# A change to a kernel

A Trainium2 kernel in raw Bass. Each change is traced through the code before it is run; then its result is given, and at the end why.

## The inputs

From the reference program:

~~~python
D_MODEL = 2048
BATCH = 1
SEQ = 256
DEPTH = 2
N_A = DEPTH // 2
N_B = DEPTH - N_A
EXPAND = 2
D_INNER = EXPAND * D_MODEL
SSM_HEAD_DIM = 64
N_SSM_HEADS = D_INNER // SSM_HEAD_DIM
D_STATE = 128
N_GROUPS = 8
HEADS_PER_GROUP = N_SSM_HEADS // N_GROUPS
CONV_W = 4
CONV_DIM = D_INNER + 2 * N_GROUPS * D_STATE
IN_DIM = D_INNER + CONV_DIM + N_SSM_HEADS
CHUNK = 128
DIFF_HEAD_DIM = 64
N_DIFF_HEADS = D_MODEL // (2 * DIFF_HEAD_DIM)
Q_BLOCK = 128
NUM_BUCKETS = 32
MAX_DISTANCE = 128
D_FF = 4 * D_MODEL
NORM_EPS = 1e-6
kernel_name = "yoco_mamba2_diffattn_block"
~~~

The reference program's inputs, by name, type and shape:

~~~text
x: float32 [1, 256, 2048]
a_in_proj: float32 [1, 2048, 10304]
a_conv_w: float32 [1, 4, 6144]
a_conv_b: float32 [1, 6144]
a_dt_bias: float32 [1, 64]
a_A_log: float32 [1, 64]
a_D: float32 [1, 64]
a_gate_norm_w: float32 [1, 4096]
a_out_proj: float32 [1, 4096, 2048]
kv_norm_w: float32 [2048]
w_k: float32 [2048, 2048]
w_v: float32 [2048, 2048]
rel_bias: float32 [32, 16]
b_w_q: float32 [1, 2048, 2048]
b_lambda_q1: float32 [1, 64]
b_lambda_k1: float32 [1, 64]
b_lambda_q2: float32 [1, 64]
b_lambda_k2: float32 [1, 64]
b_subln_w: float32 [1, 128]
b_out_proj: float32 [1, 2048, 2048]
norm_pre_mix: float32 [2, 2048]
norm_post_mix: float32 [2, 2048]
norm_pre_mlp: float32 [2, 2048]
norm_post_mlp: float32 [2, 2048]
mlp_w1: float32 [2, 2048, 8192]
mlp_w2: float32 [2, 8192, 2048]
~~~

## The kernel

This version passes the check below. Parts that the changes do not touch are left out, as marked.

~~~python
from contextlib import ExitStack
import numpy as np
import concourse.bass as bass
from concourse import mybir
F32 = mybir.dt.float32
F32R = mybir.dt.float32r
I32 = mybir.dt.int32
BF16 = mybir.dt.bfloat16
ALU = mybir.AluOpType
ACT = mybir.ActivationFunctionType
AX = mybir.AxisListType.X
P = 128
D = 2048
S = 256
MT = S // P
DI = 2 * D
G = 8
R = 8
# ... lines 19 to 31 left out
BLK = 512
KT = D // P
NT = D // BLK
# ... lines 35 to 39 left out
LEAD = 4
SLAB = 1024
SMALL_LOADS = 9
RING = 4
UNIT = 512
X_PHASE, KV_PHASE, B_PHASE = 32, 32, (0, 0)
SLOT = SLAB + UNIT // 4
SHIFT = {"v": KV_PHASE // 4}
MLP_TURNS = ((4, 7), (5, 5), (6, 6), (7, 7), (4, 4), (5, 5), (6, 6), (7, 7))
TURN_BANKS = (((3, 3), (4, 4), (5, 5), (6, 6), (2, 2), (7, 7), (3, 3), (4, 4)), MLP_TURNS,
              ((5, 7), (6, 6), (2, 2), (7, 7), (5, 5), (6, 6), (2, 2), (7, 7)), MLP_TURNS)
# ... lines 51 to 58 stand in the diff
AWAKE, FIRST_AWAKE = 30, 16
H_STEPS = MT * len(H_PIECES)
Y_SUMS = MT * NT + 1
SEED_BITS, SEED_SLOPE, SEED_PLUS = 0x5F1FFFF9, 0.703952253, 2.38924456
CUBIC = 0.375 ** 0.5
def bucket_bounds():
    exact = BUCKETS // 2
    n = np.arange(S)
    large = exact + (np.log(np.maximum(n, 1).astype(np.float32) / exact)
                     / np.float32(np.log(MAX_DISTANCE / exact)) * (BUCKETS - exact)).astype(np.int32)
# ... lines 69 to 79 left out
class Slab:
    def __init__(self, n, number):
        self.n = number
        self.raw, self.split = n % RING, n % LEAD
        self.used = number + 1
        self.arrived = 16 * (n // RING + 1)
class Phase:
    def __init__(self, slabs, blocks, before, per_block=1):
# ... lines 88 to 94 left out
    def slab(self, k, t=0, per=0):
        if per == 0 and k >= self.slabs:
            return self.next.slab(k - self.slabs) if self.next else None
        assert per % LEAD == 0 and per % RING == 0
        n = self.first + k
        slab = Slab(n, n + t * per)
        slab.arrived += t * (16 * per // RING)
        return slab
    def features(self, b):
        return self.ready0 + self.per_block * (b + 1)
def shift_ahead(order, k):
    return SHIFT.get(order[k + LEAD][0], 0) if k + LEAD < len(order) else 0
# ... lines 107 to 110 left out
class Tally:
    def __init__(self, engine, sem):
        self.engine, self.sem, self.base, self.k, self.at = engine, sem, 0, 0, 0
    def mark(self, ins):
        ins.then_inc(self.sem, 1)
        self.k += 1
    def wait(self, back=0):
        self.engine.wait_ge(self.sem, self.at + self.k - back)
    def enter(self, t, per):
        self.base, self.k = self.base + self.k, 0
# ... lines 121 to 123 left out
        self.base, self.k = self.base + per * trips, 0
# ... lines 125 to 127 left out
def piece(n):
    return slice(n * D // PIECES, (n + 1) * D // PIECES)
def build(nc, w, out):
    mix = Phase(1 + 20 + 7 * 28 + 8, G, None)
    mlp0 = Phase(8 + 7 * 32 + 24, FF // BLK, mix)
    att = Phase(4 * 24 + 4 * 8, QG, mlp0, per_block=HG)
    mlp1 = Phase(8 + 7 * 32 + 24, FF // BLK, att)
    in_proj, out_proj = w["a_in_proj"][0], w["a_out_proj"][0]
    w_q, w_k, w_v, o_proj = w["b_w_q"][0], w["w_k"], w["w_v"], w["b_out_proj"][0]
# ... lines 137 to 143 stand in the diff
    MLP_FIRST = [(u, i) for i in range(3) for u in ("up", "next")] + units(("up", 8))[3:] + units(("next", 8))[3:]
    MLP_BODY = units(("acc0", 8), ("up0", 8), ("acc1", 8), ("up1", 8))
    MLP_LAST = units(("acc0", 8), ("acc1", 8))
    UP_BLOCK = {"up": 0, "next": 1, "up0": 2, "up1": 3}
    RS_SPREAD, RS_USED = ("next", 3), ("next", 4)
    MLP_X_TURNS = {("up", 0): 1, ("next", 0): 2, ("next", 1): 3, ("up", 2): 4, ("next", 2): 5, ("up", 3): 6, ("up", 4): 7}
    ATT_XK = {("q", 0): 1, ("q", 1): 2, ("q", 2): 3, ("q", 3): 4, ("q", 4): 5, ("q", 5): 6, ("q", 6): 7}
    ATT_X_TURNS = {("q", 0): 1, ("k", 0): 2, ("k", 1): 3, ("k", 2): 4, ("k", 3): 5, ("k", 4): 6, ("k", 5): 7}
    QKV = (("q", 8), ("k", 8), ("v", 8))
# ... lines 153 to 162 left out
    BANKS_OF = {mix: MIX_OUT_BANKS, mlp0: MLP_OUT_BANKS, att: OUT_BANKS, mlp1: MLP_OUT_BANKS}
    LAST_BANKS = {mix: (5, 6, 7), mlp0: (6, 7, 0), att: (5, 6, 7), mlp1: (6, 7, 0)}
# ... lines 165 to 167 left out
    with ctx:
# ... lines 169 to 179 left out
        def sem(name):
            return ctx.enter_context(nc.semaphore(name))
# ... lines 182 to 184 left out
        whi, wlo = halves("whl", [P, LEAD, SLOT], 0)
        xhi, xlo = halves("xhl", [P, KT, S], X_PHASE)
# ... lines 187 to 190 left out
        ident = sb("ident", [P, P])
        ones = sb("ones", [P, P])
        rs_row = sb("rs_row", [P, S])
        par = sb("par", [P, 4 * P])
        subw = sb("subw", [P, 1])
        diag = sb("diag", [P, MT, P])
# ... lines 197 to 199 left out
        sum_y, sum_h, rsy, rsh, ssg, rsg, rsa, rs_x, rs_h, rs_a, rs_k = (
# ... lines 201 to 203 left out
        ps = ctx.enter_context(nc.psum_tensor("ps", [P, 8, BLK], F32))
# ... lines 205 to 254 left out
        att_t = mb("att_t", [P, S + P])
        ob = mb("ob", [P, HG, MT, P])
        ssa = mb("ssa", [P, HG, MT])
        nmax = [mb(f"nmax{i}", [P, 4]) for i in range(2)]
        psum_ = [mb(f"psums{i}", [P, 4]) for i in range(2)]
        rinv = mb("rinv", [P, 4])
        mem.close()
        cum_dram = nc.dram_tensor("cum_scratch", [NH, S], F32, kind="Internal").ap()
        bias_dram = nc.dram_tensor("bias_scratch", [HEADS, P + S], F32, kind="Internal").ap()
        raw_in = [sem(f"raw_in{i}") for i in range(RING)]
# ... lines 265 to 271 stand in the diff
            sem("postw_in"), sem("cum_out"), sem("cumb_in"), sem("bias_out"), sem("tab_in"))
        y_zeroed, acc_added, part_done, part_added = sem("y_zeroed"), sem("acc_added"), sem("part_done"), sem("part_added")
        xt_first, x_first_hi, x_first_lo = sem("xt_first"), sem("x_first_hi"), sem("x_first_lo")
        y_sq, yw_ready, h_new, h_sq, rms_ready = sem("y_sq"), sem("yw_ready"), sem("h_new"), sem("h_sq"), sem("rms_ready")
        rows_cleared = sem("rows_cleared")
        xt_done, x_hi, x_lo = sem("xt_done"), sem("x_hi"), sem("x_lo")
        b_hi, h_ready, u_ready, u_low = sem("b_hi"), sem("h_ready"), sem("u_ready"), sem("u_low")
        xk_hi, xk_lo, rs_spread, rs_row_ready = sem("xk_hi"), sem("xk_lo"), sem("rs_spread"), sem("rs_row_ready")
        dve_chain, act_chain, pool_chain = sem("dve_chain"), sem("act_chain"), sem("pool_chain")
        dt_rows = sem("dt_rows")
        dt_done, dt_v, dt_e, dt_l, da_ready, cum_done, cum_ready = (
            sem("dt_done"), sem("dt_v"), sem("dt_e"), sem("dt_l"), sem("da_ready"), sem("cum_done"), sem("cum_ready"))
        cumt_done, cumt_ready, expd_ready = sem("cumt_done"), sem("cumt_ready"), sem("expd_ready")
        cpar_ready, gcum_ready = sem("cpar_ready"), sem("gcum_ready")
        pre_ready, conv_done, silu_done = sem("pre_ready"), sem("conv_done"), sem("silu_done")
        seg_done, decay_done = sem("seg_done"), sem("decay_done")
        spread_done, xs_ready, pool_ready, cb_ready, mt_ready = (
            sem("spread_done"), sem("xs_ready"), sem("pool_ready"), sem("cb_ready"), sem("mt_ready"))
        state_done, state_ready, y_done, zs_ready = (
            sem("state_done"), sem("state_ready"), sem("y_done"), sem("zs_ready"))
        gated, g_sq, g_added, g_summed, sums_read, ecb_ready = (
            sem("gated"), sem("g_sq"), sem("g_added"), sem("g_summed"), sem("sums_read"), sem("ecb_ready"))
        q_copied, k_copied, v_copied = sem("q_copied"), sem("k_copied"), sem("v_copied")
        lg_done, lg_ready, ex_ready, at_ready, at_t, at_copied = (
            sem("lg_done"), sem("lg_ready"), sem("ex_ready"), sem("at_ready"), sem("at_t"), sem("at_copied"))
        o_done, o_sq, o_ready, ot_done = sem("o_done"), sem("o_sq"), sem("o_ready"), sem("ot_done")
        lam_ready, lam_e, subw_ready = sem("lam_ready"), sem("lam_e"), sem("subw_ready")
        end_diag, end_done, end_h, end_copied, stored = (
            sem("end_diag"), sem("end_done"), sem("end_h"), sem("end_copied"), sem("stored"))
        block = ctx.enter_context(nc.Block())
        @block.sync
        def _(sp):
            def load(s, src, tiles):
                free = sp.lower_val(s.n + 1 - RING if isinstance(s.n, int) else sp.snap(s.n + 1 - RING))
                dst = raw[:, s.raw, :].rearrange("p (t n) -> p t n", t=tiles)
                dma = sp.dma_start(dst, src.rearrange("(t p) n -> p t n", p=P))
                if above(s.n, RING - 1):
                    dma.wait_op(lo_ready, free, "sem-ge")
                dma.then_inc(raw_in[s.raw], 16)
            def tile(mat, row, rows, col, cols):
                return mat[bass.ds(row, rows), bass.ds(col, cols)]
# ... lines 313 to 323 left out
            def rows(dst, lo, vec):
                n = vec.shape[0] // P
                sp.dma_start(dst[lo:lo + n, :], vec.rearrange("(r c) -> r c", c=P)).then_inc(small_in, 16)
# ... lines 327 to 329 left out
            for k, (unit, i) in enumerate(MIX_FIRST):
                mix_load(mix.slab(k), unit, i, 0)
                if k == LEAD - 1:
# ... lines 333 to 378 left out
            for nt in range(NT):
                cols = slice(nt * BLK, (nt + 1) * BLK)
                for t, ready in enumerate((end_h, end_copied)):
                    sp.wait_ge(ready, nt + 1)
                    sp.dma_start(out[0, t * P:(t + 1) * P, cols], h[:, t, cols]).then_inc(stored, 16)
            sp.wait_ge(stored, 16 * MT * NT)
        @block.gpsimd
        def _(pool):
# ... lines 387 to 395 left out
            g_.affine_select(out=causal[:, :], in_=causal[:, :], compare_op=ALU.is_ge, fill=0.0, base=0,
                             pattern=[[1, P]], channel_multiplier=-1).then_inc(consts_ready, 1)
# ... lines 398 to 407 left out
            for b in range(BUCKETS):
                lo, hi = P + bounds[b], P + bounds[b + 1]
# ... lines 410 to 413 left out
            def zero_y(r):
                pool.wait_ge(x_lo, KT // 2 * (r + 1))
# ... lines 416 to 426 left out
            def group(g):
# ... lines 428 to 462 left out
                g_.tensor_tensor(out=yg[:, :, :], in0=conv[:, 0:4, :], in1=column_bcast(dcol[:, bass.ds(g * 4, 4)], S),
                                 op=ALU.mult).then_inc(pool_ready, 1)
            pool.wait_ge(par_ready, 2)
# ... lines 466 to 490 left out
        def _(act):
            chain = Tally(act, act_chain)
            sc = nc.scalar
            def split(s, lo=0):
                act.wait_ge(raw_in[s.raw], s.arrived)
                if above(s.n, LEAD - 1):
                    act.wait_ge(slab_used, s.n - LEAD + 1)
                sc.activation(whi[:, s.split, lo:lo + SLAB], raw[:, s.raw, :], ACT.Copy).then_inc(hi_ready, 1)
            def square_sum(slot, src, dst, done):
                sc.activation(junk[:, slot, 0:src.shape[-1]], src, ACT.Square, accum_out=dst).then_inc(done, 1)
# ... lines 501 to 506 left out
            def x_tile(r, i, j, dst, col):
                k = 2 * i + j
                return sc.activation(dst[:, k, :], ps[:, TURN_BANKS[r][i][j], j * S:(j + 1) * S], ACT.Copy,
                                     scale=par[:, col + k:col + k + 1])
# ... lines 511 to 514 left out
            def x_halves(r, tiles, col):
                for i in tiles:
                    x_half(r, i, xhi, col, x_hi)
            def xk_half(i):
                act.wait_ge(x_lo, KT + i + 1)
                x_tile(2, i, 0, khi, 64)
                x_tile(2, i, 1, khi, 64).then_inc(xk_hi, 1)
            def x_first(r, col):
                act.wait_ge(xt_first, r)
                x_tile(r, 0, 0, xhi, col).then_inc(x_first_hi, 1)
                act.wait_ge(xt_done, KT // 2 * r + 1)
                x_tile(r, 0, 1, xhi, col).then_inc(x_hi, 1)
            def spread_rs(r):
                act.wait_ge(rs_spread, r)
                sc.activation(rs_row[:, :], ps[:, SPREAD_BANK[r], 0:S], ACT.Copy).then_inc(rs_row_ready, 1)
            def output_norm(ph, r, i):
# ... lines 531 to 537 left out
                for n, (t, lo, hi) in enumerate(LAST_PARTS):
# ... lines 539 to 542 left out
                    sc.activation(junk[:, MT + t, lo:hi], y[:, t, (NT - 1) * BLK + lo:(NT - 1) * BLK + hi], ACT.Square,
                                  accum_out=ssy[:, t, NT - 1 + n // 2:NT + n // 2]).then_inc(y_sq, 1)
            def block_hi(dst):
                for f in range(4):
                    last = sc.activation(dst[:, f, :], yg[:, f, :], ACT.Copy, scale=gpar[:, f:f + 1])
                last.then_inc(b_hi, 1)
            act.wait_ge(rows_cleared, 1)
            act.dma_start(par_rows[0:32, 0, :], w["norm_pre_mix"].rearrange("l (r c) -> (l r) c", c=P)).then_inc(norm_in, 16)
            for p in range(PIECES):
                act.wait_ge(x_in[p], 16)
                if p >= 2:
                    act.wait_ge(h_sq, MT * (p - 1))
                for t in range(MT):
                    square_sum(MT * (p % 2) + t, h[:, t, piece(p)], ssh[:, t, p:p + 1], h_sq)
# ... lines 557 to 591 stand in the diff
                    act.wait_ge(cum_ready, 1)
                    sc.activation(todend[:, :], todend[:, :], ACT.Exp).then_inc(expd_ready, 1)
                    act.wait_ge(lam_ready, 1)
                    sc.activation(neglam[:, 2:4], neglam[:, 0:2], ACT.Exp).then_inc(lam_e, 1)
            def mix_step(first, g, unit, i):
                z_first = first or is_last(g, G)
                group = g + 1 if unit == "acc" else g
                last_group = is_last(g, G)
                if first:
                    first_step(unit, i)
                if ((unit, i) == ("xs", 1) and not first) or ((unit, i) == ("acc", 1) and last_group):
                    act.wait_ge(gated, group)
                    sc.activation(zs[:, :, :], yg[:, :, :], ACT.Square).then_inc(g_sq, 1)
                if ((unit, i) == ("xs", 2) and not first) or ((unit, i) == ("acc", 2) and last_group):
                    block_hi(last_b[0] if unit == "acc" else bhi[0])
                if (unit, i) == ("xs", 7):
                    if not first:
                        act.wait_ge(silu_done, 2 * g)
                    for b in range(2):
                        sc.activation(pre[:, 2 * b:2 * b + 2, TAPS - 1:], ps[:, b, :].rearrange("p (f s) -> p f s", f=2),
                                      ACT.Copy).then_inc(pre_ready, 1)
                if (unit, i) == ("bc", 3):
                    sc.activation(pre[:, 4:6, TAPS - 1:], ps[:, 2, :].rearrange("p (f s) -> p f s", f=2),
                                  ACT.Copy).then_inc(pre_ready, 1)
                    act.wait_ge(conv_done, 2 * g + 1)
                    for f in range(4):
                        last = sc.activation(conv[:, f, :], conv[:, f, :], ACT.Silu, bias=cpar[:, TAPS, f:f + 1])
                    last.then_inc(silu_done, 1)
                if (unit, i) == SILU_BC[z_first]:
                    act.wait_ge(conv_done, 2 * g + 2)
                    for f in range(4, 6):
                        last = sc.activation(conv[:, f, :], conv[:, f, :], ACT.Silu, bias=cpar[:, TAPS, f:f + 1])
                    last.then_inc(silu_done, 1)
                if (unit, i) == DECAY[z_first]:
                    act.wait_ge(seg_done, g + 1)
                    for c in range(MT):
                        sc.activation(m[:, c, :, :], m[:, c, :, :], ACT.Exp).then_inc(decay_done, 1)
                    for half in range(2):
                        rows = slice(half * PD, (half + 1) * PD)
                        last = sc.activation(ecb[rows, :, :], cumb[rows, half::2, P:], ACT.Exp)
                    last.then_inc(ecb_ready, 1)
                if (unit, i) == SPREAD[z_first]:
                    act.wait_ge(spread_done, 2 * g + 1)
                    for c in range(MT):
                        last = sc.activation(xs[:, c, :], ps[:, c, :], ACT.Copy)
                    last.then_inc(xs_ready, 1)
                if (unit, i) == STATE[z_first]:
                    act.wait_ge(state_done, g + 1)
                    sc.activation(state[:, :], ps[:, 7, :], ACT.Copy).then_inc(state_ready, 1)
                if (unit, i) == ("z", 7):
                    sc.activation(zs[:, :, :].rearrange("p (b f) s -> p b (f s)", b=2), ps[:, 3:5, :], ACT.Silu).then_inc(zs_ready, 1)
            def steps(ph, first_k, order, body, t=0, per=0, urgent=False, early=None):
                for k, (unit, i) in enumerate(order):
                    ahead = ph.slab(first_k + k + LEAD, t, per)
                    if early:
                        early(unit, i, ph.slab(first_k + k, t, per))
                    if urgent and k >= len(order) - 2:
                        body(unit, i)
                        if ahead:
                            split(ahead, shift_ahead(order, k))
                        continue
                    if ahead:
                        split(ahead, shift_ahead(order, k))
                        act.wait_ge(hi_ready, ahead.used)
                    else:
                        act.wait_ge(slab_used, ph.slab(first_k + k).used)
                    body(unit, i)
            steps(mix, 0, MIX_FIRST, lambda u, i: mix_step(True, 0, u, i))
# ... lines 660 to 663 left out
            def mlp(ph, r, col):
                x_first(r, col)
                h_squares(r, 0)
                def low_sums(unit, i, s, b):
                    if i == 7 and unit in UP_BLOCK:
                        act.wait_ge(slab_used, s.used)
                        act.wait_ge(h_ready, ph.features(b + UP_BLOCK[unit] - 1))
                        sc.activation(relu[:, :, :].rearrange("p n (f s) -> p (n f) s", f=2), ps[:, 0:4, S:],
                                      ACT.Copy).then_inc(u_low, 1)
# ... lines 673 to 696 left out
            def attend(j, p, plan=USUAL_PLAN):
                for i in range(HG):
# ... lines 699 to 707 left out
                    if j == plan.turn_weights[i]:
                        act.wait_ge(at_t, n + 1)
                        sc.activation(att_t[:, :], ps[:, plan.weights_bank, 0:S + P], ACT.Copy).then_inc(at_copied, 1)
# ... lines 711 to 714 left out
                    if j == plan.turn_out[i]:
                        act.wait_ge(ot_done, n + 1)
                        sc.activation(att_b[p][0][:, i, :], ps[:, plan.turned_banks[i], 0:S], ACT.Copy, scale=subw[:, :]).then_inc(b_hi, 1)
            def att_step(first, g, unit, i):
# ... lines 719 to 726 left out
                if (unit, i) == ("k", 7 if first else 0):
                    sc.activation(qt[:, :, :].rearrange("p f s -> p (f s)"), ps[:, 0:2, :].rearrange("p b n -> p (b n)"),
                                  ACT.Copy).then_inc(q_copied, 1)
# ... lines 730 to 746 left out
            for nt in range(NT):
                act.wait_ge(end_done, nt + 1)
                sc.activation(h[:, 1, nt * BLK:(nt + 1) * BLK], ps[:, END_BANKS[nt], :], ACT.Copy).then_inc(end_copied, 1)
        @block.vector
        def _(dve):
            chain = Tally(dve, dve_chain)
            ve = nc.vector
            def split(s, lo=0):
                dve.wait_ge(hi_ready, s.n + 1)
                ve.tensor_tensor(out=wlo[:, s.split, lo:lo + SLAB], in0=raw[:, s.raw, :],
                                 in1=whi[:, s.split, lo:lo + SLAB].bitcast(F32),
                                 op=ALU.subtract).then_inc(lo_ready, 1)
# ... lines 759 to 783 left out
            def diagonal(rs, done):
                for t in range(MT):
                    ve.tensor_scalar(diag[:, t, :], ident[:, :], rs[:, t:t + 1], None, ALU.mult).then_inc(done, 1)
            def steps(ph, first_k, order, body, t=0, per=0, urgent=False, early=None, late=None):
                for k, (unit, i) in enumerate(order):
# ... lines 789 to 791 left out
                    if urgent and k == len(order) - 3:
                        dve.wait_ge(slab_used, ph.slab(first_k + k).used)
# ... lines 794 to 805 left out
                    if ahead:
                        split(ahead, shift_ahead(order, k))
                        dve.wait_ge(lo_ready, ahead.used)
                    else:
                        dve.wait_ge(slab_used, ph.slab(first_k + k).used)
                    body(unit, i)
            def add_output(ph, b, i, banks=OUT_BANKS):
# ... lines 813 to 815 left out
                cols = y[:, :, nt * BLK:(nt + 1) * BLK]
# ... lines 817 to 823 left out
                ve.tensor_tensor(out=cols, in0=cols, in1=ps[:, bank:bank + 2, :], op=ALU.add).then_inc(acc_added, 1)
# ... lines 825 to 833 left out
            def x_halves(r, tiles, col):
                for i in tiles:
                    dve.wait_ge(x_hi, KT // 2 * r + i + 1)
                    x_tile(r, i, 0, xhi, xlo, col)
                    x_tile(r, i, 1, xhi, xlo, col).then_inc(x_lo, 1)
# ... lines 839 to 843 left out
            def weigh_y(r, nt, halves=range(MT)):
                dve.wait_ge(postw_in, 16 * (r + 1))
                dve.wait_ge(y_sq, Y_SUMS * (r + 1) if nt == NT - 1 else Y_SUMS * r + MT * (nt + 1))
                cols = slice(nt * BLK, (nt + 1) * BLK)
# ... lines 848 to 852 left out
            def last_output(ph, r, i):
# ... lines 854 to 856 left out
                for n, (t, lo, hi) in enumerate(LAST_PARTS):
                    if n < 2:
                        dve.wait_ge(part_done, 2 * r + n + 1)
                    else:
                        dve.wait_ge(slab_used, ph.slab(ph.slabs - 1).used)
                    cols, total = y[:, t, (NT - 1) * BLK + lo:(NT - 1) * BLK + hi], ps[:, LAST_BANKS[ph][n], lo:hi]
                    if ph is mix:
                        ins = ve.scalar_tensor_tensor(out=cols, in0=total, scalar=rsg[:, t:t + 1], in1=cols,
                                                      op0=ALU.mult, op1=ALU.add)
                    else:
                        ins = ve.tensor_tensor(out=cols, in0=cols, in1=total, op=ALU.add)
# ... lines 868 to 871 left out
            def residual(r, n):
                lo, hi = H_PIECES[n]
                dve.wait_ge(yw_ready, NT * r + lo // BLK + 1)
                for t in range(MT):
                    ve.scalar_tensor_tensor(out=h[:, t, lo:hi], in0=y[:, t, lo:hi], scalar=rsy[:, t:t + 1],
                                            in1=h[:, t, lo:hi], op0=ALU.mult, op1=ALU.add).then_inc(h_new, 1)
# ... lines 878 to 882 left out
            def boundary(r, ph, col):
# ... lines 884 to 887 left out
                x_tile(r + 1, 0, 0, xhi, xlo, col).then_inc(x_first_lo, 1)
                dve.wait_ge(x_hi, KT // 2 * (r + 1) + 1)
                x_tile(r + 1, 0, 1, xhi, xlo, col).then_inc(x_lo, 1)
                residual(r, 2)
                if ph is att:
                    xk_halves((0,))
                    split(ph.slab(2))
                    residual(r, 3)
                    x_halves(r + 1, (1,), col)
                    split(ph.slab(3))
                    xk_halves((1,))
                    return
                split(ph.slab(2))
                residual(r, 3)
                x_halves(r + 1, (1,), col)
                weigh_y(r, 2, (1,))
                split(ph.slab(3))
            def last_norm(r):
                y_factor(r, 3)
                ve.tensor_scalar(diag[:, 1, :], ident[:, :], rsy[:, 1:2], None, ALU.mult).then_inc(end_diag, 1)
                for nt in range(NT):
                    if nt == 2:
                        weigh_y(r, 3, (1,))
                    cols = slice(nt * BLK, (nt + 1) * BLK)
                    ve.scalar_tensor_tensor(out=h[:, 0, cols], in0=y[:, 0, cols], scalar=rsy[:, 0:1], in1=h[:, 0, cols],
                                            op0=ALU.mult, op1=ALU.add).then_inc(end_h, 1)
            def block_lo(hi, lo):
                for f in range(4):
                    last = ve.scalar_tensor_tensor(out=lo[:, f, :], in0=yg[:, f, :], scalar=gpar[:, f:f + 1],
                                                   in1=hi[:, f, :].bitcast(F32), op0=ALU.mult, op1=ALU.subtract)
                last.then_inc(h_ready, 1)
            def gate_factor(g):
                dve.wait_ge(g_summed, g)
                ve.tensor_copy(ssg, ps[:, 7, 0:MT]).then_inc(sums_read, 1)
                dve.wait_ge(sums_read, g)
                inverse_rms(rsg, ssg, BLK, 1e-5)
# ... lines 924 to 932 stand in the diff
                x_halves(0, (k,), 0)
            def lambdas():
                dve.wait_ge(lam_in, 64)
                for i in range(2):
                    link(ve.tensor_tensor(out=lamv[:, 2 * i, :], in0=lamv[:, 2 * i, :], in1=lamv[:, 2 * i + 1, :], op=ALU.mult))
                    last = ve.reduce_sum(neglam[:, i:i + 1], lamv[:, 2 * i, :], AX)
                last.then_inc(lam_ready, 1)
            def time_steps():
                dve.wait_ge(heads_in, 48)
# ... lines 942 to 944 left out
                link(ve.tensor_scalar(tmp[:, 0, :, :], dt[:, :, :], -1.0, None, ALU.mult))
                ve.tensor_tensor(out=tmp[:, 0, :, :], in0=tmp[:, 0, :, :], in1=dt[:, :, :], op=ALU.max).then_inc(dt_v, 1)
                link(ve.tensor_scalar(dt[:, :, :], dt[:, :, :], 0.0, None, ALU.max))
                for half in range(2):
                    rows = slice(half * PD, (half + 1) * PD)
# ... lines 950 to 957 left out
                link(ve.tensor_tensor(out=da[:, :, :], in0=da[:, :, :], in1=tmp[:, 1, :, :], op=ALU.mult))
                dve.wait_ge(dt_e, 2)
                link(ve.tensor_tensor(out=tmp[:, 3, :, :], in0=tmp[:, 3, :, :], in1=tmp[:, 0, :, :], op=ALU.add))
                link(ve.tensor_tensor(out=tmp[:, 3, :, :], in0=tmp[:, 3, :, :], in1=da[:, :, :], op=ALU.mult))
                link(ve.tensor_tensor(out=dt[:, :, :], in0=dt[:, :, :], in1=tmp[:, 3, :, :], op=ALU.add))
                ve.scalar_tensor_tensor(out=da[:, :, :], in0=dt[:, :, :], scalar=-1.0,
                                        in1=hd[:, 1, :].unsqueeze(1).to_broadcast([P, MT, NH]),
                                        op0=ALU.mult, op1=ALU.mult).then_inc(da_ready, 1)
            def dt_out(unit, i):
                if unit == "dt":
                    dve.wait_ge(slab_used, mix.slab(5).used)
                    ve.tensor_copy(cumt[:, :], ps[0:NH, 7, 0:S]).then_inc(dt_rows, 1)
            def first_step(unit, i):
                if unit == "xs" and i < 2:
                    x_halves(0, (4 + i,), 0)
                if (unit, i) == ("xs", 2):
                    x_halves(0, (6, 7), 0)
# ... lines 975 to 992 left out
            def convolve(first, g, unit):
                lo, hi = (0, 4) if unit == "xs" else (4, 6)
# ... lines 995 to 1001 left out
                for tap in range(1, TAPS):
                    for f in range(lo, hi):
                        chain.wait(back=hi - lo - 1)
# ... lines 1005 to 1011 left out
            def mix_step(first, g, unit, i):
# ... lines 1013 to 1048 left out
                if (unit, i) == ("z", 7):
# ... lines 1050 to 1060 left out
                    ve.tensor_tensor(out=yg[:, :, :], in0=yg[:, :, :], in1=zs[:, :, :], op=ALU.mult).then_inc(gated, 1)
# ... lines 1062 to 1072 left out
            def mlp(ph, r, col):
                def unit_sums(which, b):
# ... lines 1075 to 1078 left out
                    for n in range(2):
                        sums = relu[:, n, :] if above(b, 1) else ps[:, UP_BANKS[which][n], :]
                        ve.scalar_tensor_tensor(out=relu[:, n, :].rearrange("p (f s) -> p f s", f=2),
                                                in0=sums.rearrange("p (f s) -> p f s", f=2), scalar=0.0,
                                                in1=rs_row[:, :].unsqueeze(1).to_broadcast([P, 2, S]),
                                                op0=ALU.max, op1=ALU.mult).then_inc(u_ready, 1)
# ... lines 1085 to 1134 left out
            def attend(j, p, plan=USUAL_PLAN):
                for i in range(HG):
# ... lines 1137 to 1166 left out
                    if j == plan.out[i]:
                        dve.wait_ge(o_sq, 2 * n + 2)
                        inverse_rms(rsa, ssa[:, i, :], P, 1e-5)
                        for c in range(MT):
                            ve.tensor_scalar(ob[:, i, c, :], ps[:, plan.out_bank, c * P:(c + 1) * P], rsa[:, c:c + 1], None,
                                             ALU.mult).then_inc(o_ready, 1)
# ... lines 1173 to 1177 left out
            def att_step(first, g, unit, i):
# ... lines 1179 to 1195 left out
                if (unit, i) == ("k", 7):
                    if first:
                        dve.wait_ge(rs_row_ready, 2)
                    ve.tensor_tensor(out=kt_[:, :, :], in0=ps[:, 3:5, :].rearrange("p b (f s) -> p (b f) s", f=2),
                                     in1=rs_row[:, :].unsqueeze(1).to_broadcast([P, HG, S]), op=ALU.mult).then_inc(k_copied, 1)
# ... lines 1201 to 1217 left out
        def _(pe):
            te = nc.tensor
# ... lines 1220 to 1224 left out
            def slot(s, tiles, lo=0):
                return [t[:, s.split, lo:lo + SLAB].rearrange("p (t n) -> p t n", t=tiles) for t in (whi, wlo)]
            def feature_major(s, i, banks, x, tiles=2, cols=BLK, half=0, last_i=7):
                pe.wait_ge(lo_ready, s.n + 1)
                wh, wl = slot(s, tiles)
                for f in range(cols // P):
                    for j in range(tiles):
                        k = i * tiles + j
                        dst = ps[:, banks[f // 2], (f % 2 + half) * S:(f % 2 + half + 1) * S]
                        c = slice(f * P, (f + 1) * P)
                        last = three(dst, (wh[:, j, c], wl[:, j, c]), (x[0][:, k, :], x[1][:, k, :]),
                                     start=(k == 0 and f % 2 + half == 0), stop=(i == last_i and j == tiles - 1))
                last.then_inc(slab_used, 1)
            def feature_major_wide(s, i):
                pe.wait_ge(lo_ready, s.n + 1)
                wh, wl = slot(s, 2)
                for f in range(4):
                    for j in range(2):
                        k = 2 * i + j
                        c = slice(f * P, (f + 1) * P)
                        te.matmul(ps[:, f, :].rearrange("p (q n) -> p q n", q=2), wh[:, j, c], xboth[:, :, k, :], start=k == 0,
                                  stop=False, skip_group_check=True)
                        last = te.matmul(ps[:, f, 0:S], wl[:, j, c], xhi[:, k, :], start=False, stop=k == KT - 1,
                                         skip_group_check=True)
                last.then_inc(slab_used, 1)
            def token_major(s, i, slabs, bank, x, tiles=2, cols=BLK, lo=0):
                pe.wait_ge(lo_ready, s.n + 1)
                wh, wl = slot(s, tiles, lo)
                for t in range(MT):
                    for j in range(tiles):
                        k = i * tiles + j
                        c = slice(t * P, (t + 1) * P)
                        if cols == BLK:
                            dst, start = ps[:, bank + t, :], k == 0
                        else:
                            dst, start = ps[:, bank, t * cols:(t + 1) * cols], k == 0 and t == 0
                        last = three(dst, (x[0][:, k, c], x[1][:, k, c]), (wh[:, j, :], wl[:, j, :]),
                                     start=start, stop=(i == slabs - 1 and j == tiles - 1))
                last.then_inc(slab_used, 1)
            def last_slabs(ph, s, i, x):
                pe.wait_ge(lo_ready, s.n + 1)
                wh, wl = slot(s, 2)
                for n, (t, lo, hi) in enumerate(LAST_PARTS):
                    for j in range(2):
                        c = slice(t * P, (t + 1) * P)
                        last = three(ps[:, LAST_BANKS[ph][n], lo:hi], (x[0][:, 2 * i + j, c], x[1][:, 2 * i + j, c]),
                                     (wh[:, j, lo:hi], wl[:, j, lo:hi]), start=i + j == 0, stop=i + j == 2)
                    if i == 1 and n < 2:
                        last.then_inc(part_done, 1)
                last.then_inc(slab_used, 1)
            def head_major(s):
                pe.wait_ge(lo_ready, s.n + 1)
                wh, wl = slot(s, KT)
                for k in range(KT):
                    last = three(ps[0:NH, 7, 0:S], (wh[:, k, :], wl[:, k, :]), (xhi[:, k, :], xlo[:, k, :]),
                                 start=k == 0, stop=k == KT - 1)
                last.then_inc(slab_used, 1)
            def turn_dt():
                pe.wait_ge(dt_rows, 1)
                for c in range(MT):
                    last = te.transpose(ps[:, 7, c * NH:(c + 1) * NH], cumt[:, c * P:(c + 1) * P], ident[0:NH, 0:NH])
                last.then_inc(dt_done, 1)
            def output(ph, s, i, b, block, banks=OUT_BANKS, ends=False):
                nt = i // 2
                if i == 0:
                    pe.wait_ge(h_ready, ph.features(b))
                a = 4 * (ph.block0 + b) + nt
                if i % 2 == 0 and ph is not mix and (nt >= 2 or ph in (mlp0, mlp1) or is_last(b, ph.blocks) or (ph is att and b == 2)):
                    pe.wait_ge(acc_added, a - 1)
                if ends and nt == NT - 1:
# ... lines 1295 to 1310 stand in the diff
                if r == 2 and i >= 3:
                    pe.wait_ge(xk_lo, max(i - 3, 1))
                for j in range(2):
                    k = 2 * i + j
                    for t in range(MT):
                        pe.wait_ge(h_new, H_STEPS * (r - 1) + MT * H_PIECE[i][j] + (t + 1 if i == 0 else MT))
                        last = te.transpose(ps[:, TURN_BANKS[r][i][j], j * S + t * P:j * S + (t + 1) * P], h[:, t, k * P:(k + 1) * P],
                                            ident[:, :])
                    if (i, j) == (0, 0):
                        last.then_inc(xt_first, 1)
                last.then_inc(xt_done, 1)
            def first_slab(r, s):
                transpose_x(r, 0)
                pe.wait_ge(lo_ready, s.n + 1)
                wh, wl = slot(s, 2)
                outs = [ps[:, f // 2, f % 2 * S:(f % 2 + 1) * S] for f in range(4)]
                cols = [slice(f * P, (f + 1) * P) for f in range(4)]
                pe.wait_ge(x_first_hi, r)
                for f in range(4):
                    te.matmul(outs[f], wh[:, 0, cols[f]], xhi[:, 0, :], start=f % 2 == 0, stop=False, skip_group_check=True)
                    te.matmul(outs[f], wl[:, 0, cols[f]], xhi[:, 0, :], start=False, stop=False, skip_group_check=True)
                pe.wait_ge(x_first_lo, r)
                for f in range(4):
                    te.matmul(outs[f], wh[:, 0, cols[f]], xlo[:, 0, :], start=False, stop=False, skip_group_check=True)
                pe.wait_ge(x_lo, KT // 2 * r + 1)
                for f in range(4):
                    last = three(outs[f], (wh[:, 1, cols[f]], wl[:, 1, cols[f]]), (xhi[:, 1, :], xlo[:, 1, :]), start=False, stop=False)
                last.then_inc(slab_used, 1)
            def keep_awake(times=AWAKE, bank=AWAKE_BANK):
                for n in range(times):
                    te.transpose(ps[:, bank, (n % 4) * P:(n % 4 + 1) * P], ident[:, :], ident[:, :])
            def spread_rs(r):
                pe.wait_ge(rms_ready, MT * r)
                for t in range(MT):
                    last = te.matmul(ps[:, SPREAD_BANK[r], t * P:(t + 1) * P], ones[:, :], diag[:, t, :], start=True, stop=True,
                                     skip_group_check=True)
                last.then_inc(rs_spread, 1)
            x, xk = (xhi, xlo), (khi, klo)
            pe.wait_ge(consts_ready, 1)
            pe.wait_ge(norm_in, 16)
            te.transpose(ps[:, 2, 0:32], par_rows[0:32, 0, :], ident[0:32, 0:32]).then_inc(par_t, 1)
            pe.wait_ge(h_sq, MT * (PIECES - 1))
            keep_awake(FIRST_AWAKE, 0)
            def turn_rows():
                pe.wait_ge(small_in, 16 * SMALL_LOADS)
                for i in range(4):
                    last = te.transpose(ps[:, 2, i * P:(i + 1) * P], par_rows[:, i, :], ident[:, :])
                last.then_inc(par_t, 1)
            def spread(g):
                pe.wait_ge(silu_done, 2 * g + 2)
                for c in range(MT):
                    for f in range(4):
                        last = te.transpose(ps[:, c, f * P:(f + 1) * P], conv[:, f, c * P:(c + 1) * P], ident[:, :])
                last.then_inc(spread_done, 1)
                te.transpose(ps[:, 2, 0:P], conv[:, 4, 0:P], ident[:, :])
                for c in range(MT):
                    cs = slice(c * P, (c + 1) * P)
                    last = te.matmul(ps[:, 2, (c + 1) * P:(c + 2) * P], conv[:, 4, cs], conv[:, 5, cs],
                                     start=True, stop=True, skip_group_check=True)
                last.then_inc(spread_done, 1)
            def mix_step(first, g, unit, i, s):
# ... lines 1372 to 1376 left out
                if unit == "bc":
                    if i == 0 and first:
                        pe.wait_ge(par_ready, 2)
# ... lines 1380 to 1386 left out
                if unit == "acc":
# ... lines 1388 to 1399 left out
                    output(mix, s, i, g - 1, (bhi[0], blo[0]), MIX_LAST_BANKS if last_group else MIX_OUT_BANKS)
# ... lines 1401 to 1409 left out
                if first and (unit, i) == ("bc", 1):
                    pe.wait_ge(cum_ready, 1)
                    for c in range(MT):
                        last = te.transpose(ps[0:NH, 7, c * P:(c + 1) * P], cum[:, c, :], ident[:, :])
# ... lines 1414 to 1418 left out
                if (unit, i) == STATE[z_first]:
# ... lines 1420 to 1423 left out
                    te.matmul(ps[:, 7, :], bt[:, :], xe[:, :], start=True, stop=True).then_inc(state_done, 1)
                if (unit, i) == ("z", 7):
                    if not first:
                        pe.wait_ge(acc_added, 4 * added)
                    for c in range(MT):
                        pe.wait_ge(mt_ready, 2 * g + c + 1)
                        for r in range(R):
                            col = (r // 2 % 2) * S + c * P
                            te.matmul(ps[r % 2 * PD:(r % 2 + 1) * PD, 5 + r // 4, col:col + P], xd[:, c, r * PD:(r + 1) * PD],
                                      m[:, c, r, :], start=True, stop=True, skip_group_check=True)
                    pe.wait_ge(state_ready, g + 1)
                    for f in range(4):
                        last = te.matmul(ps[:, 2, f * P:(f + 1) * P], state[:, f * P:(f + 1) * P], conv[:, 5, P:],
                                         start=True, stop=True, skip_group_check=True)
                    last.then_inc(y_done, 1)
            def decays():
                pe.wait_ge(da_ready, 1)
                for c in range(MT):
                    te.matmul(ps[:, 7, c * NH:(c + 1) * NH], causal[:, :], da[:, c, :], start=True, stop=True,
                              skip_group_check=True)
                te.matmul(ps[:, 7, 2 * NH:3 * NH], ones[:, :], da[:, 0, :], start=True, stop=True,
                          skip_group_check=True).then_inc(cum_done, 1)
            def sum_squares(g):
                pe.wait_ge(g_added, g)
                for c in range(MT):
                    last = te.matmul(ps[:, 7, c:c + 1], zs[:, 0, c * P:(c + 1) * P], ones[:, 0:1], start=True, stop=True,
                                     skip_group_check=True)
# ... lines 1451 to 1457 stand in the diff
                    continue
                if unit == "xs":
                    pe.wait_ge(x_lo, i + 1)
                mix_step(True, 0, unit, i, mix.slab(k))
            with pe.Fori(0, G - 2) as t:
                for k, (unit, i) in enumerate(MIX_BODY):
                    mix_step(False, t + 1, unit, i, mix.slab(21 + k, t, 28))
            for k, (unit, i) in enumerate(MIX_LAST):
                mix_step(False, G - 1, unit, i, mix.slab(189 + k))
            for k, (unit, i) in enumerate(ACC):
                if i % 2 == 0:
                    pe.wait_ge(acc_added, 4 * (G - 1) + (2 if i == 6 else i // 2 - 2))
                output(mix, mix.slab(217 + k), i, G - 1, last_b, MIX_OUT_BANKS, ends=True)
            keep_awake()
            def mlp(ph, r):
# ... lines 1473 to 1484 left out
                for k, (unit, i) in enumerate(MLP_FIRST):
                    if k == 0:
                        first_slab(r, ph.slab(0))
                    else:
                        if unit == "up":
                            pe.wait_ge(x_lo, KT // 2 * r + i + 1)
# ... lines 1491 to 1502 left out
            def attend(j, p, plan=USUAL_PLAN):
                for i in range(HG):
                    n = HG * p + i
                    if j == plan.logits[i]:
                        if i > 0:
                            pe.wait_ge(lg_ready, n)
                        for c in range(2):
                            cs = slice(c * DH, (c + 1) * DH)
                            te.matmul(ps[:, 2 + 5 * c, 0:S], qt[cs, i, P:], kt_[cs, i, :], start=True, stop=True,
                                      skip_group_check=True)
                            last = te.matmul(ps[:, 2 + 5 * c, S:S + P], qt[cs, i, 0:P], kt_[cs, i, 0:P], start=True,
                                             stop=True, skip_group_check=True)
                        last.then_inc(lg_done, 1)
                    if j == plan.out[i]:
# ... lines 1517 to 1519 left out
                        te.matmul(ps[:, plan.out_bank, P:2 * P], att_t[:, 0:P], v[:, 0, i * P:(i + 1) * P], start=True, stop=False,
                                  skip_group_check=True)
                        te.matmul(ps[:, plan.out_bank, P:2 * P], att_t[:, P:2 * P], v[:, 1, i * P:(i + 1) * P], start=False, stop=True,
                                  skip_group_check=True)
                        te.matmul(ps[:, plan.out_bank, 0:P], att_t[:, 2 * P:], v[:, 0, i * P:(i + 1) * P], start=True, stop=True,
                                  skip_group_check=True).then_inc(o_done, 1)
# ... lines 1526 to 1567 left out
            for k, (unit, i) in enumerate(ATT[0]):
                if k == 0:
                    first_slab(2, att.slab(0))
                else:
                    if unit == "q":
                        pe.wait_ge(x_lo, KT + i + 1)
# ... lines 1574 to 1592 left out
            for nt, (dst, cols) in enumerate(blocks):
                pe.wait_ge(yw_ready, 3 * NT + nt + 1)
                te.matmul(dst, diag[:, 1, :], y[:, 1, cols], start=False, stop=True, skip_group_check=True).then_inc(end_done, 1)
# ... lines 1596 to 1611 left out
~~~

## The check

Each version is built for the chip and then run in the instruction-level simulator with its race detector on. The run must end, and the outputs must be finite and agree with the reference within bounds. A version can fail by a data race, a semaphore race, a deadlock, NaN or inf, wrong values, a read of memory that it has not written, or a refusal by the build. The simulator fills memory that was never written with NaN and refuses most reads of bytes that still belong to an earlier tile. The race detector takes semaphore waits and drains, with what follows from them, as order. Queue order serves between TensorE's matmuls and transposes, except in the row-tile case below; on another engine it does not order a compute instruction's write after an earlier compute instruction's read, whatever the distance. It also counts as data races, when nothing orders them, two engines on one PSUM bank and 32-partition quadrant, reads included; two matmuls from different row tiles of one tiling mode into one bank and quadrant; and two Pool instructions in which different Q7 cores both read or both write the same 16 partitions, the cores being counted from each operand's start partition. A wait on an engine's compute instruction covers its earlier compute instructions. Most reads of SBUF or PSUM bytes last written under another tensor's name are refused, padding included.

## Change 1, to the kernel above

~~~diff
--- before.py
+++ after.py
@@ -51,8 +51,6 @@
 SPREAD_BANK = (None, 6, 2, 6)
 AWAKE_BANK = 2
 END_BANKS = (1, 2, 3, 4)
-X_PIECES = ((0, 256), (256, 512), (512, 1024), (1024, 1536), (1536, 2048))
-X_PIECE = (0, 1, 2, 2, 3, 3, 4, 4)
 H_PIECES = ((0, 128), (128, 256), (256, 512), (512, 1024), (1024, 1536), (1536, 2048))
 H_PIECE = ((0, 1), (2, 2), (3, 3), (3, 3), (4, 4), (4, 4), (5, 5), (5, 5))
 LAST_PARTS = ((0, 0, 512), (1, 0, 256), (1, 256, 512))
@@ -137,7 +135,7 @@
     def units(*names):
         return [(n, i) for n, c in names for i in range(c)]
     MIX_FIRST = units(("xs", 5)) + units(("dt", 1)) + units(("xs", 8))[5:] + units(("bc", 4), ("z", 8))
-    FIRST_TURNS = {0: (0, 1), 1: (2, 3), 2: (4,), 3: (5,), 4: (6, 7)}
+    FIRST_TURNS = {0: (0, 1, 2), 1: (3,), 2: (4,), 3: (5,), 4: (6, 7)}
     MIX_BODY = units(("xs", 8), ("bc", 4), ("acc", 8), ("z", 8))
     MIX_LAST = units(("xs", 8), ("bc", 4), ("z", 8), ("acc", 8))
     ACC = units(("acc", 8))
@@ -265,7 +263,7 @@
         hi_ready, lo_ready, slab_used = sem("hi_ready"), sem("lo_ready"), sem("slab_used")
         consts_ready, small_in, norm_in = sem("consts_ready"), sem("small_in"), sem("norm_in")
         x_in = [sem(f"x_in{n}") for n in range(PIECES)]
-        x_scaled = [sem(f"x_scaled{n}") for n in range(len(X_PIECES))]
+        x_factor = sem("x_factor")
         heads_in, rel_in, lam_in = sem("heads_in"), sem("rel_in"), sem("lam_in")
         par_t, par_ready = sem("par_t"), sem("par_ready")
         postw_in, cum_out, cumb_in, bias_out, tab_in = (
@@ -557,35 +555,23 @@
             act.wait_ge(par_t, 1)
             sc.activation(par[:, 0:32], ps[:, 2, 0:32], ACT.Copy).then_inc(par_ready, 1)
             act.wait_ge(par_ready, 1)
-            def scale_x(n):
-                lo, hi = X_PIECES[n]
-                act.wait_ge(x_scaled[0], MT)
-                for t in range(MT):
-                    sc.activation(y[:, t, lo:hi], h[:, t, lo:hi], ACT.Copy, scale=rsh[:, t:t + 1]).then_inc(x_scaled[n], 1)
-            split(mix.slab(0))
-            scale_x(1)
-            x_halves(0, (0,), 0)
-            split(mix.slab(1))
-            x_halves(0, (1,), 0)
-            for k in (2, 3):
-                scale_x(k)
+            for k in range(LEAD):
                 split(mix.slab(k))
                 x_halves(0, (k,), 0)
-            scale_x(4)
             def first_step(unit, i):
                 if unit == "xs" and i < 2:
                     x_halves(0, (4 + i,), 0)
                 if (unit, i) == ("xs", 2):
                     x_halves(0, (6, 7), 0)
                 if (unit, i) == ("xs", 5):
+                    act.wait_ge(par_t, 2)
+                    sc.activation(par[:, 32:], ps[:, 2, 32:], ACT.Copy).then_inc(par_ready, 1)
                     act.wait_ge(dt_v, 1)
                     sc.activation(tmp[:, 1, :, :], tmp[:, 0, :, :], ACT.Exp, scale=-1.0)
                     sc.activation(hd[:, 1, :], hd[:, 1, :], ACT.Exp).then_inc(dt_e, 1)
                     act.wait_ge(dt_l, 1)
                     sc.activation(tmp[:, 3, :, :], tmp[:, 2, :, :], ACT.Ln).then_inc(dt_e, 1)
                 if (unit, i) == ("xs", 6):
-                    act.wait_ge(par_t, 2)
-                    sc.activation(par[:, 32:], ps[:, 2, 32:], ACT.Copy).then_inc(par_ready, 1)
                     act.wait_ge(par_ready, 2)
                     sc.mul(subw[:, :], par[:, 112:113], 1.0 - LAMBDA_INIT).then_inc(subw_ready, 1)
                 if (unit, i) == ("bc", 1):
@@ -924,9 +910,7 @@
             ve.memset(par_rows[:, :, :], 0.0).then_inc(rows_cleared, 1)
             chain.mark(ve.memset(ssy[:, 0, NT:], 0.0))
             inverse_rms_of_h(0)
-            for t in range(MT):
-                lo, hi = X_PIECES[0]
-                ve.tensor_scalar(y[:, t, lo:hi], h[:, t, lo:hi], rsh[:, t:t + 1], None, ALU.mult).then_inc(x_scaled[0], 1)
+            diagonal(rsh, x_factor)
             dve.wait_ge(par_ready, 1)
             for k in range(LEAD):
                 split(mix.slab(k))
@@ -1295,16 +1279,33 @@
                     last_slabs(ph, s, i % 2, block)
                     return
                 token_major(s, i % 2, 2, banks[nt], block)
-            def transpose_scaled_x(i):
-                pe.wait_ge(x_scaled[X_PIECE[i]], MT)
+            def turn_scaled_x(i):
                 if i >= 6:
                     pe.wait_ge(x_lo, i - 5)
                 for j in range(2):
                     for t in range(MT):
                         k = 2 * i + j
-                        last = te.transpose(ps[:, TURN_BANKS[0][i][j], j * S + t * P:j * S + (t + 1) * P], y[:, t, k * P:(k + 1) * P],
-                                            ident[:, :])
+                        pe.wait_ge(x_factor, t + 1)
+                        last = te.matmul(ps[:, TURN_BANKS[0][i][j], j * S + t * P:j * S + (t + 1) * P], h[:, t, k * P:(k + 1) * P],
+                                         diag[:, t, :], start=True, stop=True, skip_group_check=True)
                 last.then_inc(xt_done, 1)
+            def high_first(s, i):
+                pe.wait_ge(hi_ready, s.n + 1)
+                wh, wl = slot(s, 2)
+                tiles = [(f, j) for f in range(4) for j in range(2)]
+                outs = [ps[:, f // 2, f % 2 * S:(f % 2 + 1) * S] for f in range(4)]
+                cols = [slice(f * P, (f + 1) * P) for f in range(4)]
+                pe.wait_ge(x_hi, i + 1)
+                for f, j in tiles:
+                    te.matmul(outs[f], wh[:, j, cols[f]], xhi[:, 2 * i + j, :], start=i + j == 0 and f % 2 == 0, stop=False,
+                              skip_group_check=True)
+                pe.wait_ge(lo_ready, s.n + 1)
+                for f, j in tiles:
+                    te.matmul(outs[f], wl[:, j, cols[f]], xhi[:, 2 * i + j, :], start=False, stop=False, skip_group_check=True)
+                pe.wait_ge(x_lo, i + 1)
+                for f, j in tiles:
+                    last = te.matmul(outs[f], wh[:, j, cols[f]], xlo[:, 2 * i + j, :], start=False, stop=False, skip_group_check=True)
+                last.then_inc(slab_used, 1)
             def transpose_x(r, i):
                 if i >= 4:
                     pe.wait_ge(x_lo, KT // 2 * r + i - 3)
@@ -1451,7 +1452,10 @@
                 last.then_inc(g_summed, 1)
             for k, (unit, i) in enumerate(MIX_FIRST):
                 for n in FIRST_TURNS.get(k, ()):
-                    transpose_scaled_x(n)
+                    turn_scaled_x(n)
+                if k < 2:
+                    high_first(mix.slab(k), i)
+                    continue
                 if unit == "dt":
                     pe.wait_ge(x_lo, KT // 2)
                     head_major(mix.slab(k))
~~~

### Trace

1. The hunks, in order.
 - Constants: `X_PIECES` and `X_PIECE` go.
 - `FIRST_TURNS` becomes `{0: (0, 1, 2), 1: (3,), 2: (4,), 3: (5,), 4: (6, 7)}`.
 - Semaphores: the list `x_scaled` becomes one `x_factor`.
 - ACT: `scale_x` (writes of `y`) goes, leaving four rounds of `split` and `x_halves`. The `par[:, 32:]` copy out of bank 2 moves from ("xs", 6) to ("xs", 5).
 - DVE: the write of `y[:, t, 0:256]` becomes `diagonal(rsh, x_factor)`, which reads `ident` and `rsh` and writes `diag`.
 - PE: `transpose_scaled_x` becomes `turn_scaled_x`, a matmul of `h` with `diag`. `high_first` is new, for slabs 0 and 1, banks 0 and 1.
 - PE loop: `k < 2` goes through `high_first` and `continue`.

2. Arithmetic of the turn. `te.matmul(ps[...], h[:, t, k * P:(k + 1) * P], diag[:, t, :], ...)` gives out[m, n] = sum over p of h[p, m] * diag[p, n] = h[n, m] * rsh[n]. That is the transpose of the scaled x. For i = 0, bank 3 receives columns 0:128, 128:256, 256:384 and 384:512, each with `start=True`. The Trainium skill's PSUM page says such a start clears written-bits over the bank and not data; nothing accumulates here afterwards, so the four blocks stand. Both operands are SBUF tensors of 128 partitions, and the printed `spread_rs` uses `diag` as a moving operand in the same form.

3. Bank order of the turns. Turns 0, 1, 2 go to banks 3, 4, 5 at k = 0, turn 3 to bank 6 at k = 1, turn 4 to bank 2 at k = 2, turn 5 to bank 7 at k = 3, and turns 6 and 7 back to banks 3 and 4 at k = 4. Does turn 4 race with the ACT copy `par[:, 0:32]` out of bank 2? PE has by then passed `pe.wait_ge(x_hi, i + 1)` with i = 1, and those increments follow the ACT copy. Turns 6 and 7 wait `x_lo` at 1 and 2, and DVE's pass over tile i follows ACT's through `x_hi`. Banks 3 and 4 are free. `head_major` takes bank 7 after `x_lo` reaches 8. This closes.

4. `high_first`. At k = 0: wait `hi_ready` 1, `x_hi` 1, then eight high matmuls. The start falls on (f, j) = (0, 0) for bank 0 and (2, 0) for bank 1. f = 1 and f = 3 use the other halves, whose bits those starts cleared, so their first matmul overwrites and the rest add. At k = 1, i + j is at least 1, so no start occurs and the sums continue. The low weights wait `lo_ready` s.n + 1, the low x waits `x_lo` i + 1. The products are hi·hi, lo·hi and hi·lo, as in the printed `first_slab`. One `slab_used` increment per slab keeps the count. `keep_awake(FIRST_AWAKE, 0)` also writes bank 0, but earlier on the same PE queue.

5. Can the start deadlock? PE turns 0 to 2 need only `x_factor`. ACT does split 0, then x tile 0 after `xt_done` 1; DVE does split 0 after `hi_ready` 1, then x tile 0 after `x_hi` 1. `high_first(0)` then completes. Turn 3 waits on nothing further, and slab 1 repeats the pattern. Turn 4 needs no new `x_lo`. ACT's four rounds need `xt_done` up to 4, all issued by k = 1. The cycle does not close on itself.

6. The moved `par` copy. At ("xs", 5), k = 6, ACT has already split slab 10. `act.wait_ge(par_t, 2)` needs `turn_rows`, whose call stands in left-out lines. The PE steps xs 5, 6 and 7 need slabs 6 to 8, which DVE splits at steps 2 to 4, before any wait on `dt_e` at xs 5 could hold it. A call at any of those steps is reachable. The `par_ready` 2 wait for `subw` at xs 6 still follows. No cycle follows from the printed lines.

7. Users of `y`. The removed writes leave `y` unwritten until the pool's `zero_y`, which waits `pool.wait_ge(x_lo, KT // 2 * (r + 1))`; that wait stays valid. Its stores are left out, and no printed reader of `y` comes before them. `h` is read by PE now, long before the first `residual` write.

8. Reuse of `diag`. Its next DVE write comes at a later norm. DVE's `x_halves(0, (6, 7), 0)` waits `x_hi`, which ACT raises after `xt_done` 8, after the last turn. The write after read is ordered. `x_factor` has one producer: `done` goes up once per t, and `pe.wait_ge(x_factor, t + 1)` asks for 1 and 2.

9. New DVE read of `ident`. `ve.tensor_scalar(diag[:, t, :], ident[:, :], rs[:, t:t + 1], None, ALU.mult)` now runs near the start of the DVE program. Who writes `ident`, and what orders DVE after it? PE's first use stands behind `pe.wait_ge(consts_ready, 1)`, and `consts_ready` is raised in the gpsimd block by the mask construction. The writer is therefore Pool, although its exact line is left out.

10. The DVE order before that read. The program starts with `ve.memset(par_rows...)`, the `ssy` memset, then `inverse_rms_of_h(0)`, then `diagonal`. The body of `inverse_rms_of_h` is left out; the data it needs is `ssh`, from ACT's squares signalled by `h_sq`. ACT reaches those squares after `rows_cleared` (a DVE signal) and `x_in` (loads of x). `act.wait_ge(par_t, 1)`, which would carry PE's `consts_ready`, comes only after the squares. So `h_sq` carries no order from Pool.

11. Could `par_ready` help? It carries the chain Pool, `consts_ready`, PE, `par_t`, ACT, `par_ready`, DVE. But `dve.wait_ge(par_ready, 1)` stands on the line after `diagonal(rsh, x_factor)`. In the old code no printed DVE read of `ident` precedes that wait: the removed lines read `h` and `rsh` only. The order that once covered `ident` now arrives one statement late.

12. What the race means in effect. Pool probably finishes the constants long before x has been loaded and squared, so the values would likely be right. The detector counts order by waits and drains, not by time, so a Pool write and a DVE read of `ident` with no wait between them is a data race. A `consts_ready` wait inside the left-out helper would undo this.

13. Weighing. The matmul turn, `high_first`, the bank order and the moved copy all close. The unordered first read of `ident` by DVE does not close on the printed lines, and the detector would meet it at the start of the run. The forecast is a data race on `ident` between Pool and the Vector engine, with some doubt left by the helper that is out of sight.

Verdict before the run: it fails with a data race (chance of passing: 27 in 100).

### Result

The version failed with a data race.

~~~text
RaceCondition: Single-core race (core 0)
READ(ident) without proper synchronization with prior op WRITE(ident) which is Pool instruction #10, but this READ is only synchronized with Pool instructions through #4.
Prior Instruction I-1062 :  PL TensorScalarAffineSelect out=[dt.float32@ident_set:[[128, 128], [1, 128]]] in=[R[Pool_val_1065353216_1063], dt.float32@ident_set:[[128, 128], [1, 128]]] base=0 pattern=[[-1, 128]] channel_multiplier=1 compare_op=AluOpType.not_equal fill_value=nan 
Current Instruction I-3681 : DVE TensorScalarPtr wait:S[dve_chain]>=16 out=[dt.float32@diag_set:[[256, 128], [1, 128]]] in=[dt.float32@ident_set:[[128, 128], [1, 128]], dt.float32@stat_set+6:[[22, 128], [1, 1]]] op0=AluOpType.mult reverse0=False op1=AluOpType.bypass reverse1=False apply_transpose=False is_tensor_scalar_addr=False is_scalar_tensor_tensor=False is_tensor_tensor_scan=False negate_second_output=False  update:S[x_factor]++1
~~~

## Trying a fix

Steps 9 to 11 found this fault. Pool's #10 is the `ident` write; I-3681 is the DVE instruction raising `x_factor`, ordered only through Pool's #4. A `consts_ready` wait before `diagonal(rsh, x_factor)` supplies the order; no printed later DVE read of `ident` precedes `par_ready`.

~~~diff
--- before.py
+++ after.py
@@ -911,4 +911,5 @@
             chain.mark(ve.memset(ssy[:, 0, NT:], 0.0))
             inverse_rms_of_h(0)
+            dve.wait_ge(consts_ready, 1)
             diagonal(rsh, x_factor)
             dve.wait_ge(par_ready, 1)
~~~

PE's uses of `ident` already rest on `consts_ready` at 1, so that count should cover Pool's write for DVE too. A cycle is unlikely: Pool's constants would have to wait for DVE work behind `diagonal`, while ACT's `par_t` wait already depends on them. The remaining risk is a second fault hidden by the early stop, in `high_first`, the reused banks or the moved `par` copy, whose partner `turn_rows` has its call left out. Passing is likely. Chance of passing: 86 in 100.

The patched version passed the check.

The run confirms that `consts_ready` at 1 orders the `ident` write before DVE's read and that the added wait closes no cycle; the patched version was not run on a chip. The patch cures the fault. It gives up only the freedom to form `diag` before Pool's counted constants are done, and keeps the whole change. No run tested `high_first`, the matmul turn or the moved `par` copy alone. The printed chain `consts_ready`, `par_t`, `par_ready` suggests another cure, which no run tried: `dve.wait_ge(par_ready, 1)` moved ahead of `diagonal(rsh, x_factor)`.

## Why change 1 failed

The deciding rule is the check's: the race detector takes only waits and drains as order between Pool and DVE. Before the change, the printed DVE lines ahead of `dve.wait_ge(par_ready, 1)` read `h` and `rsh`, so that wait protected the later reads of `ident`.

The Trainium skill's architecture page also calls unsynchronised concurrent access to the same memory a real hazard. On a chip x could be scaled with an unfinished identity, though Pool likely finishes first.

The trace in hindsight. Steps 9 and 11 hold and decided it. Step 9 inferred Pool as the writer of `ident` from left-out lines, which the message confirms. Step 12 left open a `consts_ready` wait inside `inverse_rms_of_h`; the message rules out any wait there that orders the `ident` write. It also shows DVE ordered after Pool instructions only through #4, short of the `ident` write. What holds is that no order before the read reaches the `ident` write. The patched version passes with `high_first`, the matmul turn, the bank order and the moved `par` copy unchanged, so the run bears out the closures in steps 2 to 8 for the simulator, though it tested none of them alone.

To carry over. When a change makes an engine read a constant earlier than before, find the constant's writer and check that a wait ordering that write stands before the new read on the same engine, not one statement after.
